# A change to a kernel

A Trainium2 kernel in Tile for eight cores. Each change is traced through the code before it is run; then its result is given, and at the end why.

## The inputs

From the reference program:

~~~python
D_MODEL = 1024
BATCH = 1
SEQ = 1024
DEPTH = 1
N_MEM = 256
DN_HEADS = 4
DN_HEAD_DIM = 128
DN_CONV = 4
DN_CHUNK = 64
SA_HEADS = 4
SA_HEAD_DIM = 64
SA_KV_RANK = 128
IDX_HEADS = 8
IDX_DIM = 64
IDX_TOPK_MAX = 256
QBLOCK = 128
MEM_HEADS = 4
MEM_HEAD_DIM = 64
DN_WIDTH = DN_HEADS * DN_HEAD_DIM
SA_WIDTH = SA_HEADS * SA_HEAD_DIM
MEM_WIDTH = MEM_HEADS * MEM_HEAD_DIM
MIX_WIDTH = DN_WIDTH + SA_WIDTH + MEM_WIDTH
IN_SPLITS = (
    DN_WIDTH, DN_WIDTH, DN_WIDTH, DN_WIDTH, DN_HEADS, DN_HEADS,
    SA_WIDTH, SA_KV_RANK, SA_WIDTH, IDX_HEADS * IDX_DIM, IDX_DIM, IDX_HEADS,
    MEM_WIDTH, MEM_WIDTH,
)
IN_WIDTH = sum(IN_SPLITS)
DEEPNORM_ALPHA = (2.0 * DEPTH) ** 0.25
DEEPNORM_BETA = (8.0 * DEPTH) ** -0.25
LN_EPS = 1e-5
RMS_EPS = 1e-6
kernel_name = 'hybrid_deltanet_dsa_memory_deepnorm'
_drawn_inputs = setup_float32
def setup_float32(seed: int = 0) -> dict:
    key = jax.random.key(0)
    ks = jax.random.split(key, 14)
    nrm = jax.random.normal
    x = nrm(ks[0], (BATCH, SEQ, D_MODEL), jnp.float32)
    mem = nrm(ks[1], (BATCH, N_MEM, D_MODEL), jnp.float32)
    w_in = nrm(ks[2], (DEPTH, D_MODEL, IN_WIDTH), jnp.float32) * D_MODEL ** -0.5
    v0 = 2 * DN_WIDTH
    w_in = w_in.at[:, :, v0:v0 + DN_WIDTH].multiply(DEEPNORM_BETA)
    conv_w = nrm(ks[3], (DEPTH, DN_CONV, 3 * DN_WIDTH), jnp.float32) * DN_CONV ** -0.5
    dn_a_log = jnp.log(jax.random.uniform(ks[4], (DEPTH, DN_HEADS), jnp.float32, 1.0, 16.0))
    dt = jnp.exp(jax.random.uniform(ks[5], (DEPTH, DN_HEADS), jnp.float32,
                                    float(np.log(1e-3)), float(np.log(1e-1))))
    dn_dt_bias = dt + jnp.log(-jnp.expm1(-dt))
    dn_norm_w = 1.0 + 0.02 * nrm(ks[6], (DEPTH, DN_HEAD_DIM), jnp.float32)
    kv_norm_w = 1.0 + 0.02 * nrm(ks[7], (DEPTH, SA_KV_RANK), jnp.float32)
    w_uk = nrm(ks[8], (DEPTH, SA_HEADS, SA_KV_RANK, SA_HEAD_DIM), jnp.float32) * SA_KV_RANK ** -0.5
    w_uv = nrm(ks[9], (DEPTH, SA_HEADS, SA_KV_RANK, SA_HEAD_DIM), jnp.float32) * (SA_KV_RANK ** -0.5 * DEEPNORM_BETA)
    w_mem_kv = nrm(ks[10], (DEPTH, D_MODEL, 2 * MEM_WIDTH), jnp.float32) * D_MODEL ** -0.5
    w_mem_kv = w_mem_kv.at[:, :, MEM_WIDTH:].multiply(DEEPNORM_BETA)
    w_out = nrm(ks[11], (DEPTH, MIX_WIDTH, D_MODEL), jnp.float32) * (MIX_WIDTH ** -0.5 * DEEPNORM_BETA)
    ln_g = 1.0 + 0.02 * nrm(ks[12], (DEPTH, D_MODEL), jnp.float32)
    ln_b = 0.02 * nrm(ks[13], (DEPTH, D_MODEL), jnp.float32)
    return {'x': x, 'mem': mem, 'w_in': w_in, 'conv_w': conv_w, 'dn_a_log': dn_a_log,
            'dn_dt_bias': dn_dt_bias, 'dn_norm_w': dn_norm_w, 'kv_norm_w': kv_norm_w,
            'w_uk': w_uk, 'w_uv': w_uv, 'w_mem_kv': w_mem_kv, 'w_out': w_out,
            'ln_g': ln_g, 'ln_b': ln_b}
def setup_float32(seed=0):
    import zlib
    import numpy as np
    out = dict(_drawn_inputs(seed))
    spreads = {}
    factors = {'mem': 6.608,
     'dn_a_log': 2.915,
     'dn_norm_w': 59.472,
     'kv_norm_w': 26.665,
     'w_uk': 2.796,
     'w_mem_kv': 5.886,
     'ln_g': 8.359,
     'ln_b': 7.939}
    for name, (base, spread) in spreads.items():
        noise = np.random.default_rng([zlib.crc32(name.encode()), seed]).standard_normal(out[name].shape)
        drawn = base * np.exp(spread * noise) if base else spread * noise
        out[name] = __import__('jax').numpy.asarray(drawn.astype(out[name].dtype))
    for name, factor in factors.items():
        out[name] = (out[name] * factor).astype(out[name].dtype)
    return out
def setup_inputs():
    return {k: jnp.asarray(v).astype(jnp.bfloat16) for k, v in setup_float32(0).items()}
~~~

## The kernel

This version passes the check below. Parts that the changes do not touch are left out, as marked.

~~~python
import math
import ml_dtypes
import numpy as np
import concourse.bass as bass
from concourse import mybir
F32 = mybir.dt.float32
BF = mybir.dt.bfloat16
FP16 = mybir.dt.float16
A = mybir.AluOpType
AF = mybir.ActivationFunctionType
AX = mybir.AxisListType
GROUPS = [list(range(8))]
ALPHA = 2.0 ** 0.25
NIT = 11
BIS_LO = 2.0 ** -7
def input_shard_spec():
    return {}
def _consts():
    i = np.arange(128)
    ident = np.eye(128, dtype=np.float32)
    ones = np.ones((128, 128), np.float32)
    masks = []
# ... lines 23 to 57 left out
def kernel(tc, ins, outs):
    nc = tc.nc
    V, S, G, T = nc.vector, nc.scalar, nc.gpsimd, nc.tensor
# ... lines 61 to 66 left out
    d_cm = nc.inline_tensor(cm_h, name="c_cm")
    d_pc = nc.inline_tensor(pc_h, name="c_pc")
    pid = nc.partition_id()
# ... lines 70 to 72 left out
    def mm(tile, out_ap, lhsT, rhs, start=True, stop=True):
        ins_ = T.matmul(out_ap, lhsT=lhsT, rhs=rhs, start=start, stop=stop)
        _chain(tile, ins_)
        return ins_
    def tr(tile, out_ap, in_ap, ident):
        ins_ = T.transpose(out_ap, in_ap, ident)
        _chain(tile, ins_)
        return ins_
    NOSYNC = mybir.DependencyInfo(mybir.DependencyClass.NoSync, mybir.DependencyReason.DATA)
    SYNC = mybir.DependencyInfo(mybir.DependencyClass.Sync, mybir.DependencyReason.DATA)
    def after(a, b, kind=NOSYNC):
        tc.add_manual_dep(a.ins, b.ins.name, kind, reason="order")
    phase = {"pre": None, "members": []}
    def new_phase(name):
        pre = S.preload_act_table_set(name)
        for m in phase["members"]:
            after(pre, m)
        phase["pre"], phase["members"] = pre, []
    def act(out_ap, in_ap, func, **kw):
        ins_ = S.activation(out_ap, in_ap, func, **kw)
        if func in (AF.Ln, AF.Tanh):
            after(ins_, phase["pre"])
            phase["members"].append(ins_)
        return ins_
    def _chain(tile, ins_):
        prev = last.get(id(tile))
        if prev is not None:
            tc.add_manual_dep(
                ins_.ins, prev[1].ins.name,
                mybir.DependencyInfo(mybir.DependencyClass.NoSync, mybir.DependencyReason.DATA),
                reason="order in bank",
            )
        last[id(tile)] = (tile, ins_)
    with tc.sbuf_pool(name="sb", bufs=1) as sb, tc.psum_pool(name="pp", bufs=1) as pp:
        def st(shape, dt, name):
            return sb.tile(shape, dt, name=name)
        def ps(dt=F32, cols=None):
            cols = cols or (512 if dt == F32 else 1024)
            return pp.tile([128, cols], dt, name="ps", tag="ps", bufs=3)
        def qs(dt=F32):
            return pp.tile([128, 512 if dt == F32 else 1024], dt, name="qs", tag="qs", bufs=1)
        def big():
            return pp.tile([128, 1024], F32, name="big", tag="big", bufs=2)
# ... lines 116 to 119 left out
        xh = sb.tile([128, 4, 1024], BF, name="xh", tag="B8a", bufs=1)
        xhalo = st([3, 1024], BF, "xhalo")
        win = w_in[0].rearrange("(kt p) n -> p kt n", p=128)
# ... lines 123 to 127 left out
        wqi = sb.tile([128, 8, 512], BF, name="wqi", tag="B8b", bufs=1)
        nc.sync.dma_start(wqi[:], win[:, :, 2696:3208])
        xhv = x[0, bass.ds(half * 512, 512), :].rearrange("(t p) c -> p t c", p=128)
        wbq = st([128, 8, 264], BF, "wbq")
# ... lines 132 to 135 left out
        for b in range(3):
            nc.sync.dma_start(cw[:, b, :], cwv[bass.ds(h * 128, 128), b, :])
        hsc = st([128, 4], BF, "hsc")
        nc.sync.dma_start(hsc[:, 0:1], ins["dn_dt_bias"][0:1, bass.ds(h, 1)].to_broadcast([128, 1]))
        nc.sync.dma_start(hsc[:, 1:2], ins["dn_a_log"][0:1, bass.ds(h, 1)].to_broadcast([128, 1]))
        nc.sync.dma_start(hsc[:, 2:3], ins["dn_norm_w"].rearrange("o d -> d o"))
        nc.sync.dma_start(cf[:], d_cf[:])
        kvw = st([128, 128], BF, "kvw")
        nc.sync.dma_start(kvw[:], ins["kv_norm_w"][0:1, :].to_broadcast([128, 128]))
        ident = cb[:, 0:128]
        ones = cb[:, 128:256]
        lmask = [cb[:, 256 + 128 * i : 384 + 128 * i] for i in range(7)]
        maskT = cf[:, 0:128]
        identf = cf[:, 128:256]
        col = lambda i: cf[:, 256 + i : 257 + i]
        halfc = pc[:, 0:1]
        ident16 = st([128, 128], FP16, "ident16")
        V.tensor_copy(ident16[:], ident)
        qiT = st([128, 4, 2, 128], FP16, "qiT")
        G.memset(qiT[:], 0.0)
        wukT = st([128, 4, 128], BF, "wukT")
        G.memset(wukT[:], 0.0)
        xoT = st([128, 8, 128], BF, "xoT")
        p = ps(BF)
        for kt in range(8):
            tr(p, p[:, kt * 128 : kt * 128 + 128], xo[:, kt * 128 : kt * 128 + 128], ident)
        xoTf = xoT[:].rearrange("p a b -> p (a b)")
        V.tensor_copy(xoTf[:, 0:512], p[:, 0:512])
        S.copy(xoTf[:, 512:1024], p[:, 512:1024])
        payk = st([128, 128], FP16, "payk")
        allk = st([128, 8, 128], FP16, "allk")
        pk = ps()
        for e in range(2):
            for kt in range(8):
                mm(pk, pk[64 * e : 64 * e + 64, 0:128], wkw[:, kt, 0:64], xoT[:, kt, :], kt == 0, kt == 7)
        i_payk = V.tensor_copy(payk[:], pk[:, 0:128])
        with tc.collective(replica_groups=GROUPS, shared_outs=[allk[:]], sems=1, stream="ag1") as cc:
            cc.remote_dma_broadcast_einops(allk[:], payk[:], remote_sem=cc.sems[0], repeat="R p f -> S p R f")
            cc.wait_inc(cc.sems[0], 16, acquire=[allk[:]])
        wcol = st([128, 8], F32, "wcol")
        p = ps()
        for kt in range(8):
            mm(p, p[:, 0:8], xoT[:, kt, :], wkw[:, kt, 64:72], kt == 0, kt == 7)
        S.copy(wcol[:], p[:, 0:8])
        tick = st([128, 1], F32, "tick")
        i_tick = G.memset(tick[:], 0.0)
        after(i_tick, i_payk, SYNC)
        late = []
        def ld(out_ap, in_ap):
            i_ = nc.sync.dma_start(out_ap, in_ap)
            late.append(i_)
            after(i_, i_tick, SYNC)
            if len(late) > 1:
                after(i_, late[-2])
        ld(xh[:, 0:2, :], xhv[:, 0:2, :])
        ld(xh[:, 2:4, :], xhv[:, 2:4, :])
        ld(xhalo[:], x[0, bass.ds(half * 509, 3), :])
        ld(wbq[:], win[:, :, 2048:2312])
        cmk = sb.tile([128, 1024], BF, name="cmk", tag="B2c", bufs=1)
        ld(cmk[:], d_cm[bass.ds(pid, 1), :, :].rearrange("o p c -> p (o c)"))
        wdn = sb.tile([128, 8, 4, 128], BF, name="wdn", tag="B8c", bufs=1)
        def load_wdn(b):
            ld(wdn[:, :, b, :], w_in[0][:, bass.ds(h * 128 + 512 * b, 128)].rearrange("(kt p) n -> p kt n", p=128))
        load_wdn(1)
        load_wdn(0)
        ld(cb[:, 256:1152], d_cb[:, 256:1152])
        load_wdn(2)
        load_wdn(3)
        wc = st([128, 8, 128], BF, "wc")
        ld(wc[:], win[:, :, 2312:2440])
        wqz = st([128, 8, 2, 64], BF, "wqz")
        wkv = st([128, 8, 2, 64], BF, "wkv")
        for b in range(2):
            ld(wqz[:, :, b, :], w_in[0][:, bass.ds(h * 64 + 3280 + 256 * b, 64)].rearrange("(kt p) n -> p kt n", p=128))
        mem = sb.tile([128, 2, 1024], BF, name="mem", tag="B4m", bufs=1)
        ld(mem[:], ins["mem"][0].rearrange("(t p) c -> p t c", p=128))
        for b in range(2):
            ld(wkv[:, :, b, :], ins["w_mem_kv"][0][:, bass.ds(h * 64 + 256 * b, 64)].rearrange("(kt p) n -> p kt n", p=128))
        wuk = st([128, 4, 64], BF, "wuk")
        wuv = st([128, 4, 64], BF, "wuv")
        ld(wuk[:], ins["w_uk"][0].rearrange("h r d -> r h d"))
        ld(wuv[:], ins["w_uv"][0].rearrange("h r d -> r h d"))
        k2 = st([2, 1536], BF, "k2")
        ld(k2[:], d_k2[:])
        wzs = st([128, 8, 256], BF, "wzs")
        ld(wzs[:], win[:, :, 2440:2696])
        wo = st([128, 6, 1024], BF, "wo")
        ld(wo[:], ins["w_out"][0, 0:768, :].rearrange("(kt p) n -> p kt n", p=128))
        wom = sb.tile([128, 4, 1024], BF, name="wom", tag="B8a", bufs=1)
        ld(wom[64:128, :, :], ins["w_out"][0, 768:1024, :].rearrange("(kt p) n -> p kt n", p=64))
        xT = sb.tile([128, 8, 512], BF, name="xT", tag="B8d", bufs=1)
        xhT = st([128, 8, 4], BF, "xhT")
        wbr = sb.tile([128, 2, 8, 128], BF, name="wbr", tag="B4c", bufs=1)
        def x_part(t):
            p = ps(BF)
            for kt in range(8):
                tr(p, p[:, kt * 128 : kt * 128 + 128], xh[:, t, kt * 128 : kt * 128 + 128], ident)
            src = p[:].rearrange("p (a b) -> p a b", a=8)
            dst = xT[:, :, t * 128 : t * 128 + 128]
            V.tensor_copy(dst[:, 0:3, :], src[:, 0:3, :])
            S.copy(dst[:, 3:8, :], src[:, 3:8, :])
        def x_halo():
            p = ps(BF)
            for kt in range(8):
                tr(p, p[:, kt * 4 : kt * 4 + 3], xhalo[:, kt * 128 : kt * 128 + 128], ident[0:3, 0:3])
            V.tensor_copy(xhT[:, :, 0:3], p[:, 0:32].rearrange("p (a b) -> p a b", a=8)[:, :, 0:3])
            for b in (1, 0):
                (V if b else G).tensor_copy(wbr[:, b, :, :], wbq[:, :, bass.ds(h + 4 * b, 1)].to_broadcast([128, 8, 128]))
        gp = {}
        def gate_mm(b):
            gp[b] = ps()
            for kt in range(8):
                mm(gp[b], gp[b][:], wbr[:, b, kt, :], xT[:, kt, :], kt == 0, kt == 7)
# ... lines 249 to 258 left out
        g0 = sb.tile([128, 512], F32, name="g0", tag="T2", bufs=6)
        g1 = sb.tile([128, 512], F32, name="g1", tag="T2", bufs=6)
        g2 = sb.tile([128, 512], F32, name="g2", tag="T2", bufs=6)
# ... lines 262 to 278 left out
        dif = sb.tile([128, 512], F32, name="dif", tag="T2", bufs=6)
# ... lines 280 to 282 left out
        E = st([128, 512], BF, "E")
# ... lines 284 to 294 left out
        bt = sb.tile([128, 512], F32, name="bt", tag="T2", bufs=6)
# ... lines 296 to 298 left out
        V.tensor_scalar(beta[:], bt[:], 1.0, 0.5, op0=A.add, op1=A.mult)
        V.tensor_scalar(betah[:], bt[:], 1.0, 0.25, op0=A.add, op1=A.mult)
        cd = st([128, 12, 128], BF, "cd")
        G.tensor_tensor(
            cd[:], ident.unsqueeze(1).to_broadcast([128, 12, 128]),
            cw[:].rearrange("p a b -> p (a b)").unsqueeze(2).to_broadcast([128, 12, 128]), op=A.mult)
        hp = st([128, 3, 516], BF, "hp")
        x2 = {}
        for b in (1, 0):
            p = ps()
            for kt in range(8):
                mm(p, p[:], wdn[:, kt, b, :], xT[:, kt, :], kt == 0, kt == 7)
            S.copy(hp[:, b, 3:515], p[:])
            py = ps()
            for kt in range(8):
                mm(py, py[:, 0:3], wdn[:, kt, b, :], xhT[:, kt, 0:3], kt == 0, kt == 7)
            V.tensor_scalar(hp[:, b, 0:3], py[:, 0:3], halfc, None, op0=A.mult)
            for j in range(4):
                mm(py, py[:], cd[:, b * 4 + j, :], hp[:, b, j : j + 512], j == 0, j == 3)
            th = sb.tile([128, 512], F32, name="th", tag="T2", bufs=6)
            act(th[:], py[:], AF.Tanh, scale=0.5)
            x2[b] = st([128, 512], BF, "x2%d" % b)
            V.scalar_tensor_tensor(x2[b][:], th[:], 1.0, py[:], op0=A.add, op1=A.mult)
        new_phase("natural_log_exp_and_others")
        xn = {}
        for b in (1, 0):
            sq = sb.tile([128, 512], BF, name="sq", tag="sq", bufs=2)
            V.tensor_tensor(sq[:], x2[b][:], x2[b][:], op=A.mult)
            p = ps()
            mm(p, p[:], ones, sq[:])
            l = sb.tile([128, 512], F32, name="lnt", tag="T2", bufs=6)
            if b == 1:
                act(l[:], p[:], AF.Ln, bias=col(0))
            else:
                act(l[:], p[:], AF.Ln, scale=128.0, bias=col(1))
            r = sb.tile([128, 512], BF, name="rn", tag="rn", bufs=2)
            act(r[:], l[:], AF.Exp, scale=-0.5)
            xn[b] = st([128, 512], BF, "xn%d" % b)
            V.tensor_tensor(xn[b][:], x2[b][:], r[:], op=A.mult)
        knT, qnT = xn[1], xn[0]
        kbT = st([128, 512], BF, "kbT")
        V.tensor_tensor(kbT[:], knT[:], beta[:], op=A.mult)
        csl = [slice(n * 128, n * 128 + 128) for n in range(4)]
        LT = st([128, 512], BF, "LT")
        p = ps()
        for n in range(4):
            mm(p, p[:, csl[n]], knT[:, csl[n]], kbT[:, csl[n]])
        V.tensor_tensor(LT[:], p[:], E[:], op=A.mult)
        p = qs()
        for blk in range(4):
            for kt in range(8):
                mm(p, p[:, blk * 128 : blk * 128 + 128], wqi[:, kt, blk * 128 : blk * 128 + 128], xoT[:, kt, :], kt == 0, kt == 7)
        pv_ = p[:].rearrange("p (a b) -> p a b", a=4)
        S.copy(qiT[0:64, :, 0, :], pv_[0:64])
        V.tensor_copy(qiT[64:128, :, 1, :], pv_[64:128])
        sc = big()
        lg = big()
        lgq = qs()
        banks = [(lg, lg[:, 0:512]), (lg, lg[:, 512:1024]), (lgq, lgq[:])]
        pend = []
        def score_acc():
            j, c, dg, rl = pend.pop(0)
            T.matmul(sc[:, 512 * c : 512 * c + 512], lhsT=dg[:], rhs=rl[:], start=j == 0, stop=j == 7)
        for j in range(8):
            dg = sb.tile([128, 128], FP16, name="dg", tag="dg", bufs=3)
            G.tensor_scalar(dg[:], ident16[:], wcol[:, j : j + 1], None, op0=A.mult)
            for c in range(2):
                pt_, pb_ = banks[(2 * j + c) % 3]
                T.matmul(pb_.rearrange("p (a b) -> p a b", a=4), lhsT=qiT[:, j // 2, j % 2, :], rhs=allk[:, 4 * c : 4 * c + 4, :], start=True, stop=True)
                rl = sb.tile([128, 512], FP16, name="rl", tag="rl", bufs=4)
                if c == 0:
                    S.activation(rl[:], pb_, AF.Relu)
                else:
                    V.tensor_scalar(rl[:], pb_, 0.0, None, op0=A.max)
                pend.append((j, c, dg, rl))
            if j:
# ... lines 375 to 380 left out
        AT = st([128, 512], BF, "AT")
# ... lines 382 to 412 left out
        for kt in range(8):
# ... lines 414 to 416 left out
        X = st([128, 512], BF, "X0")
        XT = st([128, 512], BF, "XT0")
        L1 = st([128, 512], BF, "L1")
        V.tensor_tensor(v4(L1), v4(LT), b4(lmask[0]), op=A.mult)
        V.tensor_tensor(v4(XT), b4(ident), v4(L1), op=A.subtract)
# ... lines 422 to 424 left out
        V.tensor_tensor(v4(X), b4(ident), v4(p), op=A.subtract)
# ... lines 426 to 430 left out
        for lv in range(1, 7):
            Ls = sb.tile([128, 512], BF, name="Ls", tag="Ls", bufs=3)
            G.tensor_tensor(v4(Ls), v4(LT), b4(lmask[lv]), op=A.mult)
            for g in range(2):
# ... lines 435 to 437 left out
                P1 = sb.tile([128, 256], BF, name="P1", tag="P1%d" % g, bufs=2)
# ... lines 439 to 443 left out
                if lv < 6:
# ... lines 445 to 447 left out
                    XX = sb.tile([128, 512], BF, name="XX", tag="Xq%d" % g, bufs=2)
                    S.copy(XX[:], p[:])
                    Xg[g], XTg[g] = XX[:, 256:512], XX[:, 0:256]
                else:
                    S.copy(XTend[:, g * 256 : g * 256 + 256], p[:, 0:256])
        XT = XTend
        new_phase("exp_and_others")
        th = sb.tile([128, 512], F32, name="th", tag="T2", bufs=6)
        act(th[:], vraw[:], AF.Tanh, scale=0.5)
        x2[2] = st([128, 512], BF, "x22")
        V.scalar_tensor_tensor(x2[2][:], th[:], 1.0, vraw[:], op0=A.add, op1=A.mult)
        vbT = st([128, 512], BF, "vbT")
        G.tensor_tensor(vbT[:], x2[2][:], betah[:], op=A.mult)
        Bv = st([128, 512], BF, "Bv")
        p = qs(BF)
        for n in range(4):
            tr(p, p[:, csl[n]], vbT[:, csl[n]], ident)
        S.copy(Bv[:], p[:, 0:512])
        th = sb.tile([128, 512], F32, name="th", tag="T2", bufs=6)
        act(th[:], zraw[:], AF.Tanh, scale=0.5)
        sz = st([128, 512], BF, "sz")
        V.scalar_tensor_tensor(sz[:], th[:], 1.0, zraw[:], op0=A.add, op1=A.mult)
        pay1 = st([128, 256], FP16, "pay1")
        all1 = st([128, 8, 256], FP16, "all1")
        pc_ = qs()
        for kt in range(8):
            mm(pc_, pc_[:, 0:128], xoT[:, kt, :], wc[:, kt, :], kt == 0, kt == 7)
        css = st([128, 4], F32, "css")
        cj = st([128, 128], F32, "cj")
        S.activation(cj[:], pc_[:, 0:128], AF.Square, scale=128.0 ** -0.5, accum_out=css[:, 0:1])
        G.tensor_scalar(css[:, 1:2], css[:, 0:1], 1e-6, None, op0=A.add)
        G.tensor_tensor(css[:, 2:3], css[:, 1:2], col(6), op=A.pow)
        V.scalar_tensor_tensor(pay1[:, 128:256], pc_[:, 0:128], css[:, 2:3], kvw[:], op0=A.mult, op1=A.mult)
        pct = qs(FP16)
        tr(pct, pct[:, 0:128], pay1[:, 128:256], ident16[:])
        V.tensor_copy(pay1[:, 0:128], pct[:, 0:128])
        with tc.collective(replica_groups=GROUPS, shared_outs=[all1[:]], sems=1, stream="ag1c") as cc:
            cc.remote_dma_broadcast_einops(all1[:], pay1[:], remote_sem=cc.sems[0], repeat="R p f -> S p R f")
            cc.wait_inc(cc.sems[0], 16, acquire=[all1[:]])
        qsT = st([128, 256], FP16, "qsT")
        p = qs()
        for blk in range(2):
            for kt in range(8):
                mm(p, p[:, blk * 128 : blk * 128 + 128], wbq[:, kt, 8 + blk * 128 : 136 + blk * 128], xoT[:, kt, :], kt == 0, kt == 7)
        S.activation(qsT[:], p[:, 0:256], AF.Copy, scale=0.125)
        p = qs(BF)
        for hp2 in range(2):
            tr(p, p[:, hp2 * 128 : hp2 * 128 + 128], wuk[:, 2 * hp2 : 2 * hp2 + 2, :].rearrange("p a b -> p (a b)"), ident)
        for hh in range(4):
            o = (hh % 2) * 64
            V.tensor_copy(wukT[o : o + 64, hh, :], p[o : o + 64, (hh // 2) * 128 : (hh // 2) * 128 + 128])
        qab = st([128, 512], FP16, "qab")
        p = qs()
        for hh in range(4):
            mm(p, p[:, hh * 128 : hh * 128 + 128], wukT[:, hh, :], qsT[:, (hh // 2) * 128 : (hh // 2) * 128 + 128])
        S.copy(qab[:], p[:])
        pq = qs()
        for kt in range(8):
            mm(pq, pq[:], wqz[:, kt, :, :].rearrange("p a b -> p (a b)"), xT[:, kt, :], kt == 0, kt == 7)
        qm = st([128, 512], FP16, "qm")
        S.activation(qm[:], pq[:], AF.Copy, scale=0.125)
        szm = st([128, 512], BF, "szm")
        th = sb.tile([128, 512], F32, name="th", tag="T2d", bufs=2)
        act(th[64:128, :], pq[64:128, :], AF.Tanh, scale=0.5)
        V.scalar_tensor_tensor(szm[64:128, :], th[64:128, :], 1.0, pq[64:128, :], op0=A.add, op1=A.mult)
        szs = st([128, 256], BF, "szs")
        p = qs()
        for kt in range(8):
            mm(p, p[:, 0:256], xoT[:, kt, :], wzs[:, kt, :], kt == 0, kt == 7)
        th = sb.tile([128, 512], F32, name="th", tag="T2d", bufs=2)
        act(th[:, 0:256], p[:, 0:256], AF.Tanh, scale=0.5)
        V.scalar_tensor_tensor(szs[:], th[:, 0:256], 1.0, p[:, 0:256], op0=A.add, op1=A.mult)
        bis = st([128, 16], F32, "bis")
        Bm, rB = bis[:, 0:1], bis[:, 1:2]
        V.tensor_reduce(Bm, sc[:], axis=AX.X, op=A.max, apply_absolute_value=True)
        V.tensor_scalar(Bm, Bm, 1e-30, None, op0=A.max)
        V.reciprocal(rB, Bm)
        scs = sb.tile([128, 1024], F32, name="scs", tag="B4a", bufs=1)
        V.scalar_tensor_tensor(scs[:], sc[:], rB, cmk[:], op0=A.mult, op1=A.add)
        mid = st([128, NIT + 1], F32, "mid")
        after(V.tensor_copy(mid[:, 0:1], col(5)), i_payk)
        cnt = st([128, NIT], F32, "cnt")
        uu = st([128, 2 * NIT], F32, "uu")
        cjk = sb.tile([128, 1024], BF, name="cjk", tag="cjk", bufs=1)
        for k in range(NIT):
            m_ = mid[:, k : k + 1]
            w_ = 2.0 ** -k
            V.tensor_scalar(cjk[:], scs[:], m_, 0.0, op0=A.is_ge, op1=A.add, accum_out=cnt[:, k : k + 1])
            V.tensor_scalar(uu[:, k : k + 1], cnt[:, k : k + 1], 255.5, w_, op0=A.is_ge, op1=A.mult)
            V.scalar_tensor_tensor(mid[:, k + 1 : k + 2], uu[:, k : k + 1], -w_ / 2, m_, op0=A.add, op1=A.add)
        wl = 2.0 ** -NIT
        lo, hi, rr = bis[:, 2:3], bis[:, 3:4], bis[:, 4:5]
        V.tensor_scalar(lo, mid[:, NIT : NIT + 1], -wl, None, op0=A.add)
        V.tensor_scalar(hi, mid[:, NIT : NIT + 1], wl, None, op0=A.add)
        V.tensor_scalar(uu[:, NIT : 2 * NIT], cnt[:], 255.5, -1e5, op0=A.is_ge, op1=A.mult)
        V.scalar_tensor_tensor(uu[:, NIT : 2 * NIT], cnt[:], -256.0, uu[:, NIT : 2 * NIT], op0=A.add, op1=A.add)
        V.tensor_reduce(rr, uu[:, NIT : 2 * NIT], axis=AX.X, op=A.max, negate=True)
        cand = sb.tile([128, 1024], F32, name="cand", tag="B4e", bufs=1)
        V.scalar_tensor_tensor(cand[:], scs[:], hi, scs[:], op0=A.is_lt, op1=A.mult)
        top = st([128, 24], F32, "top")
        V.max(top[:, 0:8], cand[:])
        V.scalar_tensor_tensor(top[:, 8:16], cf[:, 264:272], rr, top[:, 0:8], op0=A.is_equal, op1=A.mult, accum_out=top[:, 16:17])
        thr = bis[:, 5:6]
        V.tensor_tensor(thr, lo, top[:, 16:17], op=A.max)
        ngm = sb.tile([128, 1024], BF, name="ngm", tag="B2b", bufs=1)
        V.tensor_scalar(ngm[:], scs[:], thr, -1e30, op0=A.is_lt, op1=A.mult)
        memT = sb.tile([128, 8, 256], BF, name="memT", tag="B4c", bufs=1)
        for t in range(2):
            p = qs(BF)
            for kt in range(8):
                tr(p, p[:, kt * 128 : kt * 128 + 128], mem[:, t, kt * 128 : kt * 128 + 128], ident)
            S.copy(memT[:, :, t * 128 : t * 128 + 128], p[:].rearrange("p (a b) -> p a b", a=8))
        kmT = st([64, 256], FP16, "kmT")
        vmt = st([128, 2, 64], FP16, "vmt")
        p = qs()
        for kt in range(8):
            mm(p, p[0:64, 0:256], wkv[:, kt, 0, :], memT[:, kt, :], kt == 0, kt == 7)
        for t in range(2):
            for kt in range(8):
                mm(p, p[:, 256 + 64 * t : 320 + 64 * t], memT[:, kt, t * 128 : t * 128 + 128], wkv[:, kt, 1, :], kt == 0, kt == 7)
        V.tensor_copy(kmT[:], p[0:64, 0:256])
        V.tensor_copy(vmt[:], p[:, 256:384].rearrange("p (a b) -> p a b", a=2))
        lngb = sb.tile([128, 2, 1024], BF, name="lngb", tag="B4c", bufs=1)
        lng, lnb = lngb[:, 0, :], lngb[:, 1, :]
        ld(lng, ins["ln_g"][0:1, :].to_broadcast([128, 1024]))
        ld(lnb, ins["ln_b"][0:1, :].to_broadcast([128, 1024]))
        pay3 = st([128, 8, 64], BF, "pay3")
        all4 = st([128, 8, 64], BF, "all4")
        mst = st([128, 12], F32, "mst")
        p = big()
        for t in range(4):
            mm(p, p[:, t * 256 : t * 256 + 256], qm[0:64, t * 128 : t * 128 + 128], kmT[:])
        V.tensor_reduce(mst[:, 0:4], p[:].rearrange("p (a b) -> p a b", a=4), axis=AX.X, op=A.max, negate=True)
        pmq = st([128, 4, 256], FP16, "pmq")
        for t in range(4):
            act(pmq[:, t, :], p[:, t * 256 : t * 256 + 256], AF.Exp, bias=mst[:, t : t + 1], accum_out=mst[:, 4 + t : 5 + t])
        V.reciprocal(mst[:, 8:12], mst[:, 4:8])
        for t in range(4):
            V.tensor_scalar(pmq[:, t, :], pmq[:, t, :], mst[:, 8 + t : 9 + t], 0.5, op0=A.mult, op1=A.mult)
        pmT = st([128, 2, 512], FP16, "pmT")
        p = qs(FP16)
        for u in range(2):
            for t in range(4):
                tr(p, p[:, u * 512 + t * 128 : u * 512 + t * 128 + 128], pmq[:, t, u * 128 : u * 128 + 128], ident16[:])
        S.copy(pmT[:].rearrange("p a b -> p (a b)"), p[:])
        pom = qs()
        for u in range(2):
            mm(pom, pom[64:128, :], vmt[:, u, :], pmT[:, u, :], u == 0, u == 1)
        V.tensor_tensor(pay3[64:128, :, :], pom[64:128, :].rearrange("p (a b) -> p a b", a=8), szm[64:128, :].rearrange("p (a b) -> p a b", a=8), op=A.mult)
        with tc.collective(replica_groups=GROUPS, shared_outs=[all4[64:128]], sems=1, stream="a2m") as cc:
            cc.remote_dma_broadcast_einops(all4[64:128], pay3[64:128], remote_sem=cc.sems[0], rearrange="R p S f -> S p R f")
            cc.wait_inc(cc.sems[0], 16, acquire=[all4[64:128]])
        U = st([128, 512], BF, "U")
        p = ps()
        for n in range(4):
            mm(p, p[:, csl[n]], XT[:, csl[n]], Bv[:, csl[n]])
        S.copy(U[:], p[:])
        Wn = st([128, 512], BF, "Wn")
        p = ps()
        for n in range(4):
            mm(p, p[:, csl[n]], XT[:, csl[n]], Bk[:, csl[n]])
        S.activation(Wn[:], p[:], AF.Copy, scale=-1.0)
        NT = st([128, 512], BF, "NT")
# ... lines 611 to 621 left out
        cur_f = sb.tile([128, 256], F32, name="sf0", tag="sf", bufs=2)
# ... lines 623 to 627 left out
        for n in range(4):
# ... lines 629 to 634 left out
            if n < 3:
                nf = sb.tile([128, 256], F32, name="sf%d" % (n + 1), tag="sf", bufs=2)
# ... lines 637 to 641 left out
        with tc.collective(replica_groups=GROUPS, shared_outs=[all2[:]], sems=1, stream="ag2") as cc:
            cc.remote_dma_broadcast_einops(all2[:], states[4][:, 0:128], remote_sem=cc.sems[0], repeat="R p f -> S p R f")
            cc.wait_inc(cc.sems[0], 16, acquire=[all2[:]])
        new_phase("natural_log_exp_and_others")
        nwh = st([128, 1], F32, "nwh")
        V.tensor_scalar(nwh[:], hs[:, 2:3], 0.5, None, op0=A.mult)
        with tc.manual_schedule(engines={mybir.EngineType.PE, mybir.EngineType.DVE, mybir.EngineType.Activation}):
            ast = st([128, 12], F32, "ast")
            PQ = sb.tile([128, 4, 1024], FP16, name="PQ", tag="B8d", bufs=1)
            lat = st([128, 512], FP16, "lat")
            plat = qs()
            sp_, pt_t = {}, {}
            def at_s(hh):
                p = sp_[hh] = big()
                for c in range(2):
                    cs = slice(512 * c, 512 * c + 512)
                    mm(p, p[:, cs].rearrange("p (a b) -> p a b", a=4), qab[:, hh * 128 : hh * 128 + 128], all1[:, 4 * c : 4 * c + 4, 0:128], True, False)
                    mm(p, p[:, cs], k2[:, 1024 + hh * 128 : 1152 + hh * 128], k2[:, cs], False, False)
                    mm(p, p[:, cs], ident, ngm[:, cs], False, True)
            def at_max(hh):
                V.tensor_reduce(ast[:, hh : hh + 1], sp_[hh][:], axis=AX.X, op=A.max, negate=True)
            def at_exp(hh):
                act(PQ[:, hh, :], sp_[hh][:], AF.Exp, bias=ast[:, hh : hh + 1], accum_out=ast[:, 4 + hh : 5 + hh])
            def at_t(hh):
                p = sp_[hh]
                for r in range(8):
                    mm(p, p[:, r * 128 : r * 128 + 128], PQ[:, hh, r * 128 : r * 128 + 128], ident16[:])
            def at_cp(hh):
                p = sp_[hh]
                PT = pt_t[hh] = sb.tile([128, 1024], FP16, name="PT", tag="PT", bufs=2)
                S.copy(PT[:, 0:512], p[:, 0:512])
                V.tensor_copy(PT[:, 512:1024], p[:, 512:1024])
            def at_l(hh):
                for r in range(8):
                    mm(plat, plat[:, hh * 128 : hh * 128 + 128], all1[:, r, 128:256], pt_t[hh][:, r * 128 : r * 128 + 128], r == 0, r == 7)
            def at_lc(hh):
                S.activation(lat[:, hh * 128 : hh * 128 + 128], plat[:, hh * 128 : hh * 128 + 128], AF.Copy, scale=1.0 / 64)
            at_s(0)
# ... lines 680 to 691 left out
            olf = sb.tile([128, 512], F32, name="olf", tag="T2", bufs=6)
# ... lines 693 to 702 left out
            of = sb.tile([128, 512], F32, name="of", tag="T2", bufs=6)
# ... lines 704 to 711 left out
            ol = sb.tile([128, 512], F32, name="ol", tag="T2", bufs=6)
            act(ol[:], pss[:], AF.Ln, scale=1.0 / 128, bias=col(3))
            orr = sb.tile([128, 512], F32, name="orr", tag="T2", bufs=6)
# ... lines 715 to 720 left out
            with tc.collective(replica_groups=GROUPS, shared_outs=[all3[:]], sems=1, stream="a2a") as cc:
                cc.remote_dma_broadcast_einops(all3[:], pay2[:], remote_sem=cc.sems[0], rearrange="R p S f -> S p R f")
                cc.wait_inc(cc.sems[0], 16, acquire=[all3[:]])
            at_lc(0)
            at_max(2)
# ... lines 726 to 738 left out
            ztn = sb.tile([128, 256], F32, name="ztn", tag="T2d", bufs=2)
            V.tensor_tensor(ztn[:].rearrange("p (a b) -> p a b", a=4), szs[:].rearrange("p (a b) -> p a b", a=4), ast[:, 8:12].unsqueeze(2).to_broadcast([128, 4, 64]), op=A.mult)
            at_l(3)
            at_lc(3)
            py = big()
            for c in range(2):
                cs = slice(512 * c, 512 * c + 512)
                for hh in range(4):
                    mm(py, py[:, cs], all4[64:128, 2 * hh : 2 * hh + 2, :].rearrange("p a b -> p (a b)"), wom[64:128, hh, cs], hh == 0, False)
            osq_ = st([128, 256], BF, "osq_")
            p = qs()
            for hh in range(4):
                mm(p, p[:, hh * 64 : hh * 64 + 64], lat[:, hh * 128 : hh * 128 + 128], wuv[:, hh, :])
            V.scalar_tensor_tensor(osq_[:], p[:, 0:256], 32.0, ztn[:], op0=A.mult, op1=A.mult)
            for c in range(2):
                cs = slice(512 * c, 512 * c + 512)
                for hh in range(4):
                    mm(py, py[:, cs], all3[:, 2 * hh : 2 * hh + 2, :].rearrange("p a b -> p (a b)"), wo[:, hh, cs], False, False)
            osT = st([128, 256], BF, "osT")
            p = qs(BF)
            for e in range(2):
                tr(p, p[:, e * 128 : e * 128 + 128], osq_[:, e * 128 : e * 128 + 128], ident)
            S.copy(osT[:], p[:, 0:256])
            for c in range(2):
                cs = slice(512 * c, 512 * c + 512)
                for hp2 in range(2):
                    mm(py, py[:, cs], osT[:, hp2 * 128 : hp2 * 128 + 128], wo[:, 4 + hp2, cs], False, hp2 == 1)
        z = sb.tile([128, 1024], F32, name="z", tag="B4a", bufs=1)
        lnc = st([128, 8], F32, "lnc")
        V.scalar_tensor_tensor(z[:], xo[:], ALPHA, py[:], op0=A.mult, op1=A.add, accum_out=lnc[:, 0:1])
        V.tensor_scalar(lnc[:, 1:2], lnc[:, 0:1], -1.0 / 1024, None, op0=A.mult)
        V.tensor_scalar(lnc[:, 5:6], lnc[:, 0:1], -1.0 / 32768, None, op0=A.mult)
        zj = sb.tile([128, 1024], BF, name="zj", tag="B2b", bufs=1)
        S.activation(zj[:], z[:], AF.Square, scale=1.0 / 32, bias=lnc[:, 5:6], accum_out=lnc[:, 2:3])
        G.tensor_scalar(lnc[:, 3:4], lnc[:, 2:3], 1e-5, None, op0=A.add)
        G.tensor_tensor(lnc[:, 4:5], lnc[:, 3:4], col(6), op=A.pow)
        z1 = sb.tile([128, 1024], F32, name="z1", tag="B4e", bufs=1)
        V.scalar_tensor_tensor(z1[:], z[:], lnc[:, 1:2], lng, op0=A.add, op1=A.mult)
        zo = sb.tile([128, 1024], BF, name="zo", tag="B2c", bufs=1)
        V.scalar_tensor_tensor(zo[:], z1[:], lnc[:, 4:5], lnb, op0=A.mult, op1=A.add)
        ov = out[0].rearrange("(a r f) c -> a f r c", a=2, r=8)
        for c in range(2):
            cs = slice(512 * c, 512 * c + 512)
            allo = sb.tile([128, 8, 512], BF, name="allo", tag="B8b" if c == 0 else "B8c", bufs=1)
            with tc.collective(replica_groups=GROUPS, shared_outs=[allo[:]], sems=1, stream="out%d" % c) as cc:
                cc.remote_dma_broadcast_einops(allo[:], zo[:, cs], remote_sem=cc.sems[0], repeat="R p f -> S p R f")
                cc.wait_inc(cc.sems[0], 16, acquire=[allo[:]])
            nc.sync.dma_start(ov[0][:, :, cs], allo[0:64, :, :])
            nc.scalar.dma_start(ov[1][:, :, cs], allo[64:128, :, :])
~~~

## The check

Each version is built for the chip and then run in the instruction-level simulator with its race detector on. The run must end, and the outputs must be finite and agree with the reference within bounds. A version can fail by a data race, a semaphore race, a deadlock, NaN or inf, wrong values, a read of memory that it has not written, or a refusal by the build. The simulator fills memory that was never written with NaN and refuses most reads of bytes that still belong to an earlier tile. Tile gives a tile its slot at its first write; tiles of one tag take their slots in the order in which the code first writes them, while other ready work may be reordered; a deadlock over slots is found when the kernel is built.

## Change 1, to the kernel above

~~~diff
--- before.py
+++ after.py
@@ -153,8 +153,6 @@
         V.tensor_copy(ident16[:], ident)
         qiT = st([128, 4, 2, 128], FP16, "qiT")
         G.memset(qiT[:], 0.0)
-        wukT = st([128, 4, 128], BF, "wukT")
-        G.memset(wukT[:], 0.0)
         xoT = st([128, 8, 128], BF, "xoT")
         p = ps(BF)
         for kt in range(8):
@@ -191,22 +189,24 @@
         ld(xh[:, 2:4, :], xhv[:, 2:4, :])
         ld(xhalo[:], x[0, bass.ds(half * 509, 3), :])
         ld(wbq[:], win[:, :, 2048:2312])
-        cmk = sb.tile([128, 1024], BF, name="cmk", tag="B2c", bufs=1)
-        ld(cmk[:], d_cm[bass.ds(pid, 1), :, :].rearrange("o p c -> p (o c)"))
         wdn = sb.tile([128, 8, 4, 128], BF, name="wdn", tag="B8c", bufs=1)
         def load_wdn(b):
             ld(wdn[:, :, b, :], w_in[0][:, bass.ds(h * 128 + 512 * b, 128)].rearrange("(kt p) n -> p kt n", p=128))
         load_wdn(1)
         load_wdn(0)
+        wc = st([128, 8, 128], BF, "wc")
+        ld(wc[:], win[:, :, 2312:2440])
+        cmk = sb.tile([128, 1024], BF, name="cmk", tag="B2c", bufs=1)
+        ld(cmk[:], d_cm[bass.ds(pid, 1), :, :].rearrange("o p c -> p (o c)"))
         ld(cb[:, 256:1152], d_cb[:, 256:1152])
         load_wdn(2)
         load_wdn(3)
-        wc = st([128, 8, 128], BF, "wc")
-        ld(wc[:], win[:, :, 2312:2440])
         wqz = st([128, 8, 2, 64], BF, "wqz")
         wkv = st([128, 8, 2, 64], BF, "wkv")
         for b in range(2):
             ld(wqz[:, :, b, :], w_in[0][:, bass.ds(h * 64 + 3280 + 256 * b, 64)].rearrange("(kt p) n -> p kt n", p=128))
+        wzs = st([128, 8, 256], BF, "wzs")
+        ld(wzs[:], win[:, :, 2440:2696])
         mem = sb.tile([128, 2, 1024], BF, name="mem", tag="B4m", bufs=1)
         ld(mem[:], ins["mem"][0].rearrange("(t p) c -> p t c", p=128))
         for b in range(2):
@@ -217,8 +217,6 @@
         ld(wuv[:], ins["w_uv"][0].rearrange("h r d -> r h d"))
         k2 = st([2, 1536], BF, "k2")
         ld(k2[:], d_k2[:])
-        wzs = st([128, 8, 256], BF, "wzs")
-        ld(wzs[:], win[:, :, 2440:2696])
         wo = st([128, 6, 1024], BF, "wo")
         ld(wo[:], ins["w_out"][0, 0:768, :].rearrange("(kt p) n -> p kt n", p=128))
         wom = sb.tile([128, 4, 1024], BF, name="wom", tag="B8a", bufs=1)
@@ -319,6 +317,23 @@
             act(th[:], py[:], AF.Tanh, scale=0.5)
             x2[b] = st([128, 512], BF, "x2%d" % b)
             V.scalar_tensor_tensor(x2[b][:], th[:], 1.0, py[:], op0=A.add, op1=A.mult)
+        pay1 = st([128, 256], FP16, "pay1")
+        all1 = st([128, 8, 256], FP16, "all1")
+        pc_ = ps()
+        for kt in range(8):
+            mm(pc_, pc_[:, 0:128], xoT[:, kt, :], wc[:, kt, :], kt == 0, kt == 7)
+        css = st([128, 4], F32, "css")
+        cj = st([128, 128], F32, "cj")
+        S.activation(cj[:], pc_[:, 0:128], AF.Square, scale=128.0 ** -0.5, accum_out=css[:, 0:1])
+        G.tensor_scalar(css[:, 1:2], css[:, 0:1], 1e-6, None, op0=A.add)
+        G.tensor_tensor(css[:, 2:3], css[:, 1:2], col(6), op=A.pow)
+        V.scalar_tensor_tensor(pay1[:, 128:256], pc_[:, 0:128], css[:, 2:3], kvw[:], op0=A.mult, op1=A.mult)
+        pct = ps(FP16)
+        tr(pct, pct[:, 0:128], pay1[:, 128:256], ident16[:])
+        S.copy(pay1[:, 0:128], pct[:, 0:128])
+        with tc.collective(replica_groups=GROUPS, shared_outs=[all1[:]], sems=1, stream="ag1c") as cc:
+            cc.remote_dma_broadcast_einops(all1[:], pay1[:], remote_sem=cc.sems[0], repeat="R p f -> S p R f")
+            cc.wait_inc(cc.sems[0], 16, acquire=[all1[:]])
         new_phase("natural_log_exp_and_others")
         xn = {}
         for b in (1, 0):
@@ -351,8 +366,8 @@
         pv_ = p[:].rearrange("p (a b) -> p a b", a=4)
         S.copy(qiT[0:64, :, 0, :], pv_[0:64])
         V.tensor_copy(qiT[64:128, :, 1, :], pv_[64:128])
+        lg = big()
         sc = big()
-        lg = big()
         lgq = qs()
         banks = [(lg, lg[:, 0:512]), (lg, lg[:, 512:1024]), (lgq, lgq[:])]
         pend = []
@@ -467,56 +482,54 @@
         act(th[:], zraw[:], AF.Tanh, scale=0.5)
         sz = st([128, 512], BF, "sz")
         V.scalar_tensor_tensor(sz[:], th[:], 1.0, zraw[:], op0=A.add, op1=A.mult)
-        pay1 = st([128, 256], FP16, "pay1")
-        all1 = st([128, 8, 256], FP16, "all1")
-        pc_ = qs()
+        r8 = st([128, 1024], FP16, "r8")
+        p = big()
         for kt in range(8):
-            mm(pc_, pc_[:, 0:128], xoT[:, kt, :], wc[:, kt, :], kt == 0, kt == 7)
-        css = st([128, 4], F32, "css")
-        cj = st([128, 128], F32, "cj")
-        S.activation(cj[:], pc_[:, 0:128], AF.Square, scale=128.0 ** -0.5, accum_out=css[:, 0:1])
-        G.tensor_scalar(css[:, 1:2], css[:, 0:1], 1e-6, None, op0=A.add)
-        G.tensor_tensor(css[:, 2:3], css[:, 1:2], col(6), op=A.pow)
-        V.scalar_tensor_tensor(pay1[:, 128:256], pc_[:, 0:128], css[:, 2:3], kvw[:], op0=A.mult, op1=A.mult)
-        pct = qs(FP16)
-        tr(pct, pct[:, 0:128], pay1[:, 128:256], ident16[:])
-        V.tensor_copy(pay1[:, 0:128], pct[:, 0:128])
-        with tc.collective(replica_groups=GROUPS, shared_outs=[all1[:]], sems=1, stream="ag1c") as cc:
-            cc.remote_dma_broadcast_einops(all1[:], pay1[:], remote_sem=cc.sems[0], repeat="R p f -> S p R f")
-            cc.wait_inc(cc.sems[0], 16, acquire=[all1[:]])
-        qsT = st([128, 256], FP16, "qsT")
-        p = qs()
+            mm(p, p[:, 0:512], wqz[:, kt, :, :].rearrange("p a b -> p (a b)"), xT[:, kt, :], kt == 0, kt == 7)
+        for kt in range(8):
+            mm(p, p[:, 512:768], xoT[:, kt, :], wzs[:, kt, :], kt == 0, kt == 7)
         for blk in range(2):
             for kt in range(8):
-                mm(p, p[:, blk * 128 : blk * 128 + 128], wbq[:, kt, 8 + blk * 128 : 136 + blk * 128], xoT[:, kt, :], kt == 0, kt == 7)
-        S.activation(qsT[:], p[:, 0:256], AF.Copy, scale=0.125)
+                mm(p, p[:, 768 + blk * 128 : 896 + blk * 128], wbq[:, kt, 8 + blk * 128 : 136 + blk * 128], xoT[:, kt, :], kt == 0, kt == 7)
+        S.activation(r8[:], p[:], AF.Copy, scale=0.125)
+        qm = r8
+        qsT = r8[:, 768:1024]
+        ukT = st([128, 256], FP16, "ukT")
         p = qs(BF)
         for hp2 in range(2):
             tr(p, p[:, hp2 * 128 : hp2 * 128 + 128], wuk[:, 2 * hp2 : 2 * hp2 + 2, :].rearrange("p a b -> p (a b)"), ident)
-        for hh in range(4):
-            o = (hh % 2) * 64
-            V.tensor_copy(wukT[o : o + 64, hh, :], p[o : o + 64, (hh // 2) * 128 : (hh // 2) * 128 + 128])
+        S.copy(ukT[:], p[:, 0:256])
         qab = st([128, 512], FP16, "qab")
         p = qs()
         for hh in range(4):
-            mm(p, p[:, hh * 128 : hh * 128 + 128], wukT[:, hh, :], qsT[:, (hh // 2) * 128 : (hh // 2) * 128 + 128])
+            o = (hh % 2) * 64
+            b_ = slice((hh // 2) * 128, (hh // 2) * 128 + 128)
+            mm(p, p[:, hh * 128 : hh * 128 + 128], ukT[o : o + 64, b_], qsT[o : o + 64, b_])
         S.copy(qab[:], p[:])
-        pq = qs()
-        for kt in range(8):
-            mm(pq, pq[:], wqz[:, kt, :, :].rearrange("p a b -> p (a b)"), xT[:, kt, :], kt == 0, kt == 7)
-        qm = st([128, 512], FP16, "qm")
-        S.activation(qm[:], pq[:], AF.Copy, scale=0.125)
         szm = st([128, 512], BF, "szm")
         th = sb.tile([128, 512], F32, name="th", tag="T2d", bufs=2)
-        act(th[64:128, :], pq[64:128, :], AF.Tanh, scale=0.5)
-        V.scalar_tensor_tensor(szm[64:128, :], th[64:128, :], 1.0, pq[64:128, :], op0=A.add, op1=A.mult)
+        act(th[64:128, :], r8[64:128, 0:512], AF.Tanh, scale=4.0)
+        V.scalar_tensor_tensor(szm[64:128, :], th[64:128, :], 1.0, r8[64:128, 0:512], op0=A.add, op1=A.mult)
         szs = st([128, 256], BF, "szs")
+        th = sb.tile([128, 512], F32, name="th", tag="T2d", bufs=2)
+        act(th[:, 0:256], r8[:, 512:768], AF.Tanh, scale=4.0)
+        V.scalar_tensor_tensor(szs[:], th[:, 0:256], 1.0, r8[:, 512:768], op0=A.add, op1=A.mult)
+        memT = sb.tile([128, 8, 256], BF, name="memT", tag="B4c", bufs=1)
+        for t in range(2):
+            p = qs(BF)
+            for kt in range(8):
+                tr(p, p[:, kt * 128 : kt * 128 + 128], mem[:, t, kt * 128 : kt * 128 + 128], ident)
+            S.copy(memT[:, :, t * 128 : t * 128 + 128], p[:].rearrange("p (a b) -> p a b", a=8))
+        kmT = st([64, 256], FP16, "kmT")
+        vmt = st([128, 2, 64], FP16, "vmt")
         p = qs()
         for kt in range(8):
-            mm(p, p[:, 0:256], xoT[:, kt, :], wzs[:, kt, :], kt == 0, kt == 7)
-        th = sb.tile([128, 512], F32, name="th", tag="T2d", bufs=2)
-        act(th[:, 0:256], p[:, 0:256], AF.Tanh, scale=0.5)
-        V.scalar_tensor_tensor(szs[:], th[:, 0:256], 1.0, p[:, 0:256], op0=A.add, op1=A.mult)
+            mm(p, p[0:64, 0:256], wkv[:, kt, 0, :], memT[:, kt, :], kt == 0, kt == 7)
+        for t in range(2):
+            for kt in range(8):
+                mm(p, p[:, 256 + 64 * t : 320 + 64 * t], memT[:, kt, t * 128 : t * 128 + 128], wkv[:, kt, 1, :], kt == 0, kt == 7)
+        S.copy(kmT[:], p[0:64, 0:256])
+        S.copy(vmt[:], p[:, 256:384].rearrange("p (a b) -> p a b", a=2))
         bis = st([128, 16], F32, "bis")
         Bm, rB = bis[:, 0:1], bis[:, 1:2]
         V.tensor_reduce(Bm, sc[:], axis=AX.X, op=A.max, apply_absolute_value=True)
@@ -551,22 +564,6 @@
         V.tensor_tensor(thr, lo, top[:, 16:17], op=A.max)
         ngm = sb.tile([128, 1024], BF, name="ngm", tag="B2b", bufs=1)
         V.tensor_scalar(ngm[:], scs[:], thr, -1e30, op0=A.is_lt, op1=A.mult)
-        memT = sb.tile([128, 8, 256], BF, name="memT", tag="B4c", bufs=1)
-        for t in range(2):
-            p = qs(BF)
-            for kt in range(8):
-                tr(p, p[:, kt * 128 : kt * 128 + 128], mem[:, t, kt * 128 : kt * 128 + 128], ident)
-            S.copy(memT[:, :, t * 128 : t * 128 + 128], p[:].rearrange("p (a b) -> p a b", a=8))
-        kmT = st([64, 256], FP16, "kmT")
-        vmt = st([128, 2, 64], FP16, "vmt")
-        p = qs()
-        for kt in range(8):
-            mm(p, p[0:64, 0:256], wkv[:, kt, 0, :], memT[:, kt, :], kt == 0, kt == 7)
-        for t in range(2):
-            for kt in range(8):
-                mm(p, p[:, 256 + 64 * t : 320 + 64 * t], memT[:, kt, t * 128 : t * 128 + 128], wkv[:, kt, 1, :], kt == 0, kt == 7)
-        V.tensor_copy(kmT[:], p[0:64, 0:256])
-        V.tensor_copy(vmt[:], p[:, 256:384].rearrange("p (a b) -> p a b", a=2))
         lngb = sb.tile([128, 2, 1024], BF, name="lngb", tag="B4c", bufs=1)
         lng, lnb = lngb[:, 0, :], lngb[:, 1, :]
         ld(lng, ins["ln_g"][0:1, :].to_broadcast([128, 1024]))
@@ -583,7 +580,7 @@
             act(pmq[:, t, :], p[:, t * 256 : t * 256 + 256], AF.Exp, bias=mst[:, t : t + 1], accum_out=mst[:, 4 + t : 5 + t])
         V.reciprocal(mst[:, 8:12], mst[:, 4:8])
         for t in range(4):
-            V.tensor_scalar(pmq[:, t, :], pmq[:, t, :], mst[:, 8 + t : 9 + t], 0.5, op0=A.mult, op1=A.mult)
+            V.tensor_scalar(pmq[:, t, :], pmq[:, t, :], mst[:, 8 + t : 9 + t], 4.0, op0=A.mult, op1=A.mult)
         pmT = st([128, 2, 512], FP16, "pmT")
         p = qs(FP16)
         for u in range(2):
@@ -749,7 +746,7 @@
             p = qs()
             for hh in range(4):
                 mm(p, p[:, hh * 64 : hh * 64 + 64], lat[:, hh * 128 : hh * 128 + 128], wuv[:, hh, :])
-            V.scalar_tensor_tensor(osq_[:], p[:, 0:256], 32.0, ztn[:], op0=A.mult, op1=A.mult)
+            V.scalar_tensor_tensor(osq_[:], p[:, 0:256], 256.0, ztn[:], op0=A.mult, op1=A.mult)
             for c in range(2):
                 cs = slice(512 * c, 512 * c + 512)
                 for hh in range(4):
~~~

### Trace

1. The diff, in order.
 - `wukT` and its `G.memset` are removed.
 - Loads are reordered: `wc` goes before `cmk` (tag B2c), and `wzs` goes before `mem`.
 - The `pay1`/`all1` block and collective "ag1c" move up behind the conv loop. `pc_` and `pct` come from tag "ps", and the last copy is `S.copy`.
 - `lg = big()` now precedes `sc = big()`.
 - A new `r8` [128, 1024] FP16 is filled from one `big()` tile. `qm` and `qsT` become views of it.
 - `ukT` [128, 256] FP16 replaces `wukT`, and the `qab` matmuls take 64-partition operands.
 - The tanh gates read `r8` with scale 4.0.
 - The `memT`/`kmT`/`vmt` block moves before the bisection, and its copies go to ScalarE.
 - The constants change from 0.5 to 4.0 and from 32.0 to 256.0.

2. Loads. `ld` appends to `late` and orders each load behind the previous one. `wc` is written by `ld(wc[:], ...)` before the `pc_` matmuls. `cmk` is still written before `scs` reads it, and `cb[:, 256:1152]` before the lmask reads. `wzs` keeps its name and shape. The only chained load that waits on an earlier tile of its tag here is `wom` (B8a, after `xh`), and everything moved comes before it. `xh` is drained by `x_part`, whose printed inputs `xh` and `ident` do not depend on any later load. No cycle appears.

3. The early `pay1` block. The inputs are `xoT`, `wc`, `ident16`, `kvw` and `col(6)`, and all are written earlier. `css[:, 0:1]` comes from the Square, 1:2 and 2:3 from GpSimd on SBUF, and then VectorE reads 2:3. `pc_` is one bank and `pct` FP16 [128, 1024] is 2 KiB, also one bank. Tag "ps" has 3 slots, and the loop tiles `p` and `py` each end in a read that depends on nothing later. The transpose has 128 even-count FP16 outputs at offset 0. `S.copy` reads PSUM and writes SBUF, which is legal. Square is a filler function of every table set, according to the Trainium skill on ScalarE activation LUTs, so running near a phase change is harmless.

4. Collective "ag1c". It keeps its own stream, one semaphore and `wait_inc(cc.sems[0], 16, acquire=[all1[:]])`. Is the order between cores kept? Every core runs the same program: ag1, ag1c, a2m, ag2, a2a, out. `all1` is first read in `at_s`, after the acquire. The block's inputs need nothing from a later collective, so no circular wait forms.

5. Tag "big", 2 slots. First writes in code order: `lg` (score j=0, c=0), then `sc` from `score_acc`, then the new `p`, then the memory scores `p`. The new `p` needs `lg` drained by its relus, the last of them at j=7, c=1. `sc` stays live until `scs` reads it. The memory scores need either the new `p` (freed by the `r8` copy) or `sc`. The printed part shows no wait on something later. Closed for the printed lines.

6. `r8` coverage. The matmuls write columns 0:512 (bank 0 of the tile), then 512:768, 768:896 and 896:1024 (bank 1). Each start clears the flags of its whole bank, but the earlier groups there have already had their kt == 7 matmul and nothing accumulates onto them again. All 1024 columns are written before `S.activation(r8[:], p[:], AF.Copy, scale=0.125)`. These matmuls all have K=128, so they use one full-height row tile.

7. Scale arithmetic. `r8` holds z/8. Tanh with scale 4.0 gives tanh(z/2), as before. `szm` becomes (tanh+1)·z/8, and `pmq` multiplied by 4.0 instead of 0.5 restores the factor 8. `szs` is also 1/8, and 256.0 against 32.0 restores it. `pmq` is at most 4, safe in FP16. `qm[0:64, t*128 : t*128+128]` for t = 0..3 stays within columns 0:512, where partitions 0:64 are the q half. `qsT` is columns 768:1024 scaled by 0.125, as before. The values agree.

8. Engine operands of the gates. `th[64:128]` and `r8[64:128]` are two SBUF inputs starting in the same quadrant, and so are `th[:, 0:256]` and `r8[:, 512:768]` at partition 0. The quadrant hang condition is not met.

9. The memory block. `memT` (B4c) follows `wbr` and precedes `lngb`, the same tag order as before. `qs` has one slot, and each user is drained by a copy before the next begins. `kmT` and `vmt` are written in full from the regions that were computed.

10. Space. `wukT` 1024, `qsT` 512 and `qm` 1024 bytes go; `r8` 2048 and `ukT` 512 come. The net change is zero.

11. The `qab` matmuls. The lines are `o = (hh % 2) * 64` and `mm(p, p[:, hh * 128 : hh * 128 + 128], ukT[o : o + 64, b_], qsT[o : o + 64, b_])`.
 - hh=0: array rows 0-63, output columns 0:128.
 - hh=1: rows 64-127, columns 128:256.
 - hh=2: rows 0-63, columns 256:384.
 - hh=3: rows 64-127, columns 384:512.

 The index algebra is right: `ukT[o:o+64, b_]` is head hh's transposed w_uk, and the q rows of head hh sit at the same partitions. Both operands start at the same partition, 0 or 64, so they are legal.

12. Where do these outputs land? `p = qs()` is one F32 tile of 512 columns, which is 2 KiB and one bank, and each output covers all 128 partitions. So hh=0 and hh=1 write one bank and the same four quadrants from different row tiles. The Trainium skill on PSUM says that two TensorE writes from different row tiles of one tiling mode into one bank × quadrant raise the collision error, with error 1004 at 4 or more fp32 columns per matmul; here there are 128. Disjoint columns do not help.

13. Does anything separate them? `mm` calls `_chain`, which adds `DependencyClass.NoSync`: a compile-time order with no wait. No other engine stands between the four matmuls. Queue order means they start and complete in order, but the Trainium skill on TensorE says that tiles in different row groups overlap, with starts about 4 ns apart. So the writes of hh=0 and hh=1 can be in flight together. The removed code used `wukT[:, hh, :]`, zero in the other 64 partitions, with K=128, so all four were full-height matmuls. The memset that went was what kept this bank to one row tile.

14. Is the same pattern elsewhere? The memory scores use rows 0:64 for every t. The `all4`/`wom` matmuls use only rows 64:128, then full-height ones follow in the same bank, which is not two row tiles of one mode. Only the new `qab` group alternates between rows 0 and 64 within one mode.

15. Weighing. Moves, tags, scales, coverage and the collective close. What remains is the four `qab` matmuls, which alternate row tiles in one bank with no wait, on every core and every schedule. The values would be right if the writes were kept apart, so the expected first failure is a PSUM bank conflict rather than wrong numbers. The doubt is whether the checker flags two writes of one engine to disjoint columns. `_consts` is partly left out and decides nothing here.

Verdict before the run: it fails with a data race (chance of passing: 30 in 100).

### Result

The version failed with a data race.

~~~text
concourse.bass_interp.WorkerRaceCondition: Worker process crashed during simulation: 1 (exit code 1), 2 (exit code 1), 3 (exit code 1), 4 (exit code 1), 5 (exit code 1), 6 (exit code 1), 7 (exit code 1), 8 (exit code 1)
Worker 1 raised bass_rust.PsumBankConflict: PSUM bank conflict (core 0): PE WRITE(qs_905) and the earlier PE WRITE(qs_905) both use PSUM bank 3, partitions 0-31, and nothing orders them: the earlier instruction is PE instruction #746 and engine PE is only synchronized with PE instructions through #728. PSUM collision: two Tensor Engine matmuls from different row tiles (stationary operands at SBUF partitions 0 and 64, tiling mode 64x128) write the same PSUM bank quadrant (partitions 0-127 and 0-127) without ordering. The PE array runs different row tiles of one tiling mode concurrently; on trn2 [cut]
Prior Instruction I-906 :  PE Matmult out=[dt.float32@qs_905_set:[[512, 128], [1, 128]]] in=[dt.float16@r8_864_set+768:[[1024, 64], [1, 128]], dt.float16@ukT_899_set:[[256, 64], [1, 128]]] start_tensor_calc=True stop_tensor_calc=True tile_size=(64, 128) tile_position=(0, 0) ldweights=False  layer=timed_kernel
Current Instruction I-907 :  PE Matmult out=[dt.float32@qs_905_set+128:[[512, 128], [1, 128]]] in=[dt.float16@r8_864_set+66304:[[1024, 64], [1, 128]], dt.float16@ukT_899_set+16384:[[256, 64], [1, 128]]] start_tensor_calc=True stop_tensor_calc=True tile_size=(64, 128) tile_position=(64, 0) ldweights=False  layer=timed_kernel
Prior Instruction Traceback:
File "kernel.py", line 507, in kernel
mm(p, p[:, hh * 128 : hh * 128 + 128], ukT[o : o + 64, b_], qsT[o : o + 64, b_])
File "kernel.py", line 74, in mm
ins_ = T.matmul(out_ap, lhsT=lhsT, rhs=rhs, start=start, stop=stop)
~~~

## Trying a fix

Steps 11 to 13 found it: I-906 and I-907 are the `qab` matmuls of hh=0 and hh=1, row tiles (0, 0) and (64, 0), both in `qs_905`, bank 3. One repair is to finish one row tile's writes before the other's begin, keeping `ukT`.

~~~diff
--- before.py
+++ after.py
@@ -501,10 +501,12 @@
         S.copy(ukT[:], p[:, 0:256])
         qab = st([128, 512], FP16, "qab")
-        p = qs()
-        for hh in range(4):
-            o = (hh % 2) * 64
-            b_ = slice((hh // 2) * 128, (hh // 2) * 128 + 128)
-            mm(p, p[:, hh * 128 : hh * 128 + 128], ukT[o : o + 64, b_], qsT[o : o + 64, b_])
-        S.copy(qab[:], p[:])
+        qabv = qab[:].rearrange("p (b e f) -> p b e f", b=2, e=2)
+        for e in range(2):
+            o = e * 64
+            p = qs()
+            for b in range(2):
+                b_ = slice(b * 128, b * 128 + 128)
+                mm(p, p[:, b_], ukT[o : o + 64, b_], qsT[o : o + 64, b_])
+            S.copy(qabv[:, :, e, :], p[:, 0:256].rearrange("p (b f) -> p b f", b=2))
         szm = st([128, 512], BF, "szm")
         th = sb.tile([128, 512], F32, name="th", tag="T2d", bufs=2)
~~~

Each `qs` tile now holds one row tile. The tag has one slot, so the odd heads' first matmul waits for the ScalarE copy, which waited for the even heads' matmuls. The strided copy puts head 2b+e at its old columns of `qab`. No space is added, and the extra tile is drained at once, so no slot cycle should arise. A later fault that this one hid remains possible. Chance of passing: 86 in 100.

The patched version passed the check.

The run confirms that the bank conflict is gone and that no second fault showed in the check; the patched version was not run on a chip. The patch cures the fault: the single `qs` slot puts a ScalarE copy between the row tiles. It gives up the overlap of even and odd heads and copies `qab` in two parts. Two banks of a `big()` tile, one per row tile, would be another place, which no run tested.

## Why change 1 failed

The Trainium skill on PSUM decides it: different row tiles of one tiling mode must not write one bank quadrant without synchronisation, disjoint columns included. Before the change the zeroed `wukT` kept every matmul full height. A chip would be harmed: the skill measured error 1004 at 4 or more fp32 columns per matmul. This kernel's own chip behaviour is not run.

The trace in hindsight. The trace's forecast was right. Steps 11 to 13 decided it.

Wrongly attributed, step 3: "Square is a filler function of every table set, according to the Trainium skill on ScalarE activation LUTs". The filler that the page names is relu, copy, identity and abs; square stands in its list for the 1 ULP budget. The failure does not turn on it.

Too narrow, step 2: "The only chained load that waits on an earlier tile of its tag here is `wom`". The `ld` calls for `lng` and `lnb` are chained too, and their tile `lngb` waits on `memT` (tag B4c); they come after `wom` and after the memory block, so the conclusion is unchanged.

Step 14 stands for the printed lines.

The result settles the doubt in step 15: the checker does flag two PE writes to disjoint columns. Steps 2 and 5 rested partly on left-out lines; the patched version, which keeps the load order and the `big` order, passed in the simulator.

To carry over. When full-height matmul operands are replaced by slices of fewer partitions, list each matmul's start partition and output bank; different row tiles of one tiling mode writing one bank quadrant need a real wait or an explicit drain between them, or separate banks, even at disjoint columns.
